# A change to a kernel

A Trainium2 kernel in raw Bass. Each change is traced through the code before it is run; then its result is given, and at the end why.

## The inputs

From the reference program:

~~~python
D_MODEL = 1024
BATCH = 1
SEQ = 512
DEPTH = 1
MEM_LEN = 256
RET_HEADS = 4
RET_HEAD_DIM = 128
RET_WIDTH = RET_HEADS * RET_HEAD_DIM
DIFF_HEADS = 4
DIFF_HALF_DIM = 64
DIFF_V_DIM = 2 * DIFF_HALF_DIM
DIFF_WIDTH = DIFF_HEADS * DIFF_V_DIM
MIX_WIDTH = RET_WIDTH + DIFF_WIDTH
IN_COLS = 4 * RET_WIDTH + 3 * DIFF_WIDTH
MEM_HEADS = 4
MEM_HEAD_DIM = D_MODEL // MEM_HEADS
D_FF = 2816
CHUNK = 128
Q_BLOCK = 128
EPS = 1e-6
NEG_BIG = -1e30
NEG_INF = -1e30
BIG = 1e30
NSA_HEADS = 16
NSA_GROUPS = 4
NSA_HPG = NSA_HEADS // NSA_GROUPS
NSA_DH = 64
NSA_SCALE = NSA_DH ** -0.5
CMP_BLOCK = 32
CMP_STRIDE = 16
CMP_HIDDEN = 128
SEL_BLOCK = 64
SEL_TOPK = 16
N_LOCAL_FORCED = 2
WINDOW = 512
SEL_QBLOCK = 32
WIN_QBLOCK = 128
ML_HEADS = 4
ML_DH = 128
ML_CHUNK = 64
CONV_WIDTH = 4
MEM_DH = 128
MEM_SCALE = MEM_DH ** -0.5
D_FF_2 = -(-8 * D_MODEL // (3 * 256)) * 256
N_BRANCH = 3
NSA_Q = NSA_HEADS * NSA_DH
NSA_KV = NSA_GROUPS * NSA_DH
ML_W = ML_HEADS * ML_DH
def setup_inputs(seed=0):
    out = dict(first_inputs(seed))
    for name, value in second_inputs(seed + 1).items():
        if name != "x":
            out[name + "_2"] = value
    return out
def setup_inputs(seed=0):
    import zlib
    import numpy as np
    out = dict(_drawn_inputs(seed))
    spreads = {}
    factors = {'norm_ffn1': 3.304,
     'ret_norm': 5.545,
     'diff_q_norm': 4.184,
     'diff_k_norm': 4.155,
     'diff_norm': 3.497,
     'norm_mem_q': 8.0,
     'norm_mem_kv': 8.0,
     'mem_q_norm': 8.0,
     'mem_k_norm': 8.0,
     'norm_ffn2': 6.054,
     'cmp_pe_k_2': 64.0,
     'ml_conv_b_2': 28.545,
     'g_mem_2': 5.377,
     'cmp_w1_k_2': 5.018,
     'cmp_w2_k_2': 5.064,
     'cmp_pe_v_2': 8.0,
     'ml_head_g_2': 8.0}
    for name, (base, spread) in spreads.items():
        noise = np.random.default_rng([zlib.crc32(name.encode()), seed]).standard_normal(out[name].shape)
        drawn = base * np.exp(spread * noise) if base else spread * noise
        out[name] = __import__('jax').numpy.asarray(drawn.astype(out[name].dtype))
    for name, factor in factors.items():
        out[name] = (out[name] * factor).astype(out[name].dtype)
    return out
~~~

## The kernel

This version passes the check below. Parts that the changes do not touch are left out, as marked.

~~~python
from contextlib import ExitStack, contextmanager
import numpy as np
import concourse.bass as bass
from concourse import mybir
F32 = mybir.dt.float32
ACT = mybir.ActivationFunctionType
ALU = mybir.AluOpType
AX = mybir.AxisListType
P = 128
D = 1024
T = 512
M = 256
KD = D // P
TT = T // P
MT = M // P
FF = 2816
KF = FF // P
KH = KF // 2
EPS = 1e-6
NEG = -1e30
HEADS = 4
CMP_L, CMP_S, CMP_N = 32, 16, 31
GROUPS = 4
LAM_INIT = 0.2
SLOTS = 6
G_FFN1, G_MIX, G_MEMQ, G_MEMKV, G_FFN2, G_OUT, G_PRE2, G_MEM2, G_POST2, G_PREF2, G_POSTF2 = range(0, 88, 8)
C_RET, C_DQ, C_DK, C_DN = 88, 89, 90, 91
C_MQ, C_MK = 92, 94
C_LAM = 96
C_HEAD = 100
C_HEADN = 11
C_GATEB = C_HEAD + HEADS * C_HEADN
C_PE = C_GATEB + 8
NPAR = C_PE + CMP_L
K_ID, K_ONE, K_BLK = 0, 128, 256
K_BASE = 384
K_CAUS = 0
K_CAUST = 512
K_CUM = 1024
K_CADD = 1536
K_CMUL = K_CADD + TT * CMP_N
K_SEL = K_CMUL + TT * CMP_N
NTAB = K_SEL + HEADS * P
NORM = dict(stats=1, free3=1, rcp=1, rinv=1, hs=KD)
SQUARES = dict(squares=KD, sums=KD, cleared=1)
CLEAR = dict(cleared=1)
RESCALE = dict(stats=1, free3=1, rcp=1, rinv=1, xs=KD, squares=KD, sums=KD, cleared=1)
FFN_UP = dict(products=4, free0=2, free1=2)
FFN_DOWN = dict(products=4, xs=2, squares=2, sums=2)
FFN_DOWN_Z = dict(products=4, free0=1, free1=1, squares=2, sums=2)
OUT_X = dict(products=4, xs=4, squares=4, sums=4)
OUT_Z = dict(products=4, free0=2, free1=2, squares=4, sums=4)
ADD_Z = dict(stats=1, free3=1, rcp=1, rinv=1, dve=KD, xs=KD, squares=KD, sums=KD, cleared=1)
ADD_Z_LAST = dict(stats=1, free3=1, rcp=1, rinv=1, dve=KD, xs=KD)
MEM_NORM = dict(stats=1, free3=1, rcp=1, rinv=1, mems=1)
RET = dict(products=4, free0=2, free1=1, free2=1, strips=1, scores=4, free4=2, free5=2, outs=1, free7=1,
           stats=2, free3=2, sqs=1, rcp=1, rinv=1, dve=1, cats=1)
LAM = dict(stats=1, free3=1, dve=3)
DIFF = dict(products=3, free0=1, free1=1, free2=1, strips=1, stats=3, free3=3, sqs=3, rcp=3, rinv=3,
            scores=8, free4=4, free5=4, negmax=8, exps=8, dve=16, probs=4, turned=4, free6=4,
            outs=1, free7=1, cats=1)
MEM1 = dict(products=6, free0=2, free1=2, free2=1, stats=2, free3=2, sqs=2, rcp=2, rinv=2, qks=4,
            scores=4, free4=2, free5=2, negmax=4, exps=4, dve=4, probs=4, turned=4, free6=4,
            outs=2, free7=2)
NJ = 32
NSA_PRE = dict(stats=1, free3=1, turned=1, free6=1)
NSA = dict(products=5, free0=2, free1=2, free2=1, heads=1, twins=1, stats=2, free3=2,
           scores=8 + NJ, free4=4 + NJ // 2, free5=4 + NJ // 2, cmps=4, negmax=NJ, exps=4 + NJ,
           dve=20 + NJ, probs=4 + NJ, turned=2 + 4 + NJ, free6=2 + 4 + NJ, outs=2, free7=2)
GATES = dict(gates=1, acts=5, free2=1, dve=4, stats=2, free3=2, turned=1, free6=1)
SPREAD = dict(scores=8, free4=4, free5=4)
ML = dict(products=4, free0=2, free1=1, free2=1, heads=1, dve=15, convs=2, exps=4, scores=4, free4=2,
          free5=2, outs=1, turned=1, free6=1, free7=1, sqs=1, stats=1, free3=1, rcp=1, rinv=1, cats=1)
MEM2 = dict(products=3, free0=1, free1=1, free2=1, scores=4, free4=2, free5=2, negmax=4, exps=4,
            dve=4, probs=4, turned=4, free6=4, outs=1, free7=1)
MERGE = dict(products=6, free0=3, free1=3, dve=2)
STREAM = [
# ... lines 78 to 86 left out
    def __init__(self):
        self.base = {**{f"free{b}": 1 for b in range(8)}, "cats": 1, "xs": 1}
        self.turn, self.events = None, {}
    def at(self, name, more=0):
        value = self.base.get(name, 0) + more
        if self.turn is not None and self.events.get(name, 0):
            value = self.turn * self.events[name] + value
        return value
    def past(self, events, turns=1):
        for name, k in events.items():
            self.base[name] = self.base.get(name, 0) + k * turns
        for slot in range(SLOTS):
            if slot in range(events.get("products", 0)):
                self.base[f"loads{slot}"] = self.base.get(f"loads{slot}", 0) + turns
    @contextmanager
    def turns(self, engine, turns, events):
        with engine.Fori(0, turns) as i:
            self.turn = i
            self.events = {**events, **{f"loads{s}": 1 for s in range(events["products"])}}
            yield i
        self.turn, self.events = None, {}
        self.past(events, turns)
def build(nc, xT, memT, mem2T, par, con, tab, headtab, w8, w11, w4, gatew, cmpw1, cmpw2, outT):
    with ExitStack() as ctx:
        def sb(name, *shape):
            return ctx.enter_context(nc.sbuf_tensor(name, [P, *shape], F32))
        def sem(name):
            return ctx.enter_context(nc.semaphore(name))
        bank = [ctx.enter_context(nc.psum_tensor(f"bank{b}", [P, 512], F32)) for b in range(8)]
# ... lines 116 to 121 left out
        params = sb("params", NPAR)
# ... lines 123 to 127 left out
        sq = sb("sq", 2, T)
        sqh = sb("sqh", 2, T)
        var = sb("var", T)
        rc = sb("rc", T)
        rinv = sb("rinv", T)
        silu = sb("silu", 3, T)
        qs = sb("qs", 2, T)
        ks = sb("ks", 2, T)
        vs = sb("vs", T)
        PT = sb("PT", TT, T)
        sc = sb("sc", 2, T)
        ex = sb("ex", 3, T)
        strip = sb("strip", T)
        lanes = sb("lanes", 64)
# ... lines 142 to 153 left out
        o_sb = sb("o_sb", 2, T)
# ... lines 155 to 164 left out
        le = lanes[:, 16:18]
        lprod = lanes[:, 18:20]
        maxs = lanes[:, 20:22]
        cmx, csum, cgate = lanes[:, 24:28], lanes[:, 28:32], lanes[:, 32:36]
        x_loaded = sem("x_loaded")
        params_loaded = sem("params_loaded")
        consts_loaded = sem("consts_loaded")
# ... lines 172 to 175 left out
        strips = sem("head_strip_loaded")
        twins = sem("key_twins_copied")
        stored = sem("stored")
        free = [sem(f"bank{b}_free") for b in range(8)]
        products = sem("panel_products")
        stats = sem("sums_over_partitions")
        scores = sem("scores_made")
        turned = sem("probs_turned")
        outs = sem("attention_out")
        gates_made = sem("gates_made")
        rcp = sem("reciprocal_mean_square")
        hs = sem("h_tiles")
        xs = sem("x_tiles")
        negmaxs = sem("negated_maxima")
        probs = sem("probabilities")
        cmps = sem("shifted_compressed_scores")
        cats = sem("head_outputs")
        mems = sem("memory_normed")
        qks = sem("queries_keys_normed")
        dves = sem("vector_steps")
        rinvs = sem("inverse_rms")
        squares = sem("squares")
        sqs = sem("head_squares")
# ... lines 199 to 201 left out
        sums = sem("square_sums")
        cleared = sem("sum_cleared")
        heads = sem("head_tables")
        zeros_set = sem("zeros_set")
        block = ctx.enter_context(nc.Block())
        @block.sync
        def _(sp):
            n = Counts()
            panel = {8: 0, KH: 0, 4: 0}
            source = {8: w8, KH: w11, 4: w4}
            before = 4
            for phase, (turns, events, ktiles) in enumerate(STREAM):
                c = len(ktiles)
                per = {k: ktiles.count(k) for k in set(ktiles)}
                first = 0
                if phase == 0:
                    for j in range(c):
                        sp.dma_start(slot[j][:, 0:8, :], w8[j]).then_inc(loaded[j], 16)
                    n.past(events)
                    panel[8] += c
                    first = 1
                with n.turns(sp, turns - first, events) as i:
                    for j, k in enumerate(ktiles):
                        sp.wait_ge(products, n.at("products", j + 1 - min(c, before)))
                        at = panel[k] + ktiles[:j].count(k) + i * per[k]
                        src = source[k][bass.ds(at, 1)].rearrange("a p k c -> p (a k) c")
                        sp.dma_start(slot[j][:, 0:k, :], src).then_inc(loaded[j], 16)
                for k in per:
                    panel[k] += per[k] * (turns - first)
                before = c
            n.past(ADD_Z_LAST)
            done = TOTAL["xs"] - KD
            for k in range(KD):
                sp.wait_ge(xs, done + k + 1)
                sp.dma_start(outT[k], x[:, k, :]).then_inc(stored, 16)
            sp.wait_ge(stored, 16 * KD)
        @block.gpsimd
        def _(pool):
            n = Counts()
            for z in (pc[:, :, :], hidv[:, :, :], vb[:, :, :], xp[:, :, 0:3]):
                last = pool.memset(z, 0.0)
            last.then_inc(zeros_set, 1)
            def clear_sum(stat):
                pool.wait_ge(stats, n.at("stats", stat))
                pool.memset(ssum[:, :], 0.0).then_inc(cleared, 1)
            def add_square(k, parity, width=T):
                pool.wait_ge(squares, n.at("squares", k + 1))
                pool.wait_ge(sums, n.at("sums", k))
                pool.tensor_tensor(ssum[:, 0:width], ssum[:, 0:width], sq[:, parity, 0:width],
                                   ALU.add).then_inc(sums, 1)
            def sum_tiles(stat, width=T):
                clear_sum(stat)
                pool.wait_ge(cleared, n.at("cleared", 1))
                for k in range(KD):
                    add_square(k, k % 2, width)
            def sum_in_turns(turns, events, per):
                with n.turns(pool, turns, events):
                    for k in range(per):
                        add_square(k, k % 2)
            def cleared_before_turns():
                clear_sum(0)
                n.past(CLEAR)
                pool.wait_ge(cleared, n.at("cleared"))
            def ffn(down, per):
                n.past(FFN_UP, KF // 2)
                cleared_before_turns()
                sum_in_turns(4, down, per)
# ... lines 269 to 314 left out
        def _(pe):
            n = Counts()
            def panel(j, out, moving, stationary_tokens=False, k0=0, ks_=KD, start=True, stop=True, ready=None):
                pe.wait_ge(loaded[j], 16 * n.at(f"loads{j}", 1))
                if stationary_tokens:
                    for t in range(moving.shape[2] // P):
                        for k in range(ks_):
                            mm = pe.matmul(out(t), moving[:, k, t * P:(t + 1) * P], slot[j][:, k, :],
                                           start=(k == 0), stop=(k == ks_ - 1))
                else:
                    for k in range(ks_):
                        if ready is not None:
                            pe.wait_ge(hs, ready - KD + k + 1)
                        mm = pe.matmul(out, slot[j][:, k, :], moving[:, k0 + k, :],
                                       start=(start and k == 0), stop=(stop and k == ks_ - 1))
                mm.then_inc(products, 1)
            def emptied(b, more=0):
                pe.wait_ge(free[b], n.at(f"free{b}", more))
            def stat(k, matrix, *sources):
                emptied(3, k)
                width = sources[0].shape[1]
                for a, s in enumerate(sources):
                    mm = pe.matmul(bank[3][:, 0:width], matrix, s, start=(a == 0),
                                   stop=(a == len(sources) - 1))
                mm.then_inc(stats, 1)
            def norm(width=T):
                pe.wait_ge(sums, n.at("sums"))
                stat(0, ones, ssum[:, 0:width])
# ... lines 343 to 359 left out
            def out_product(events, moving, ready_sem, ready):
                with n.turns(pe, 2, events):
                    for j in range(4):
                        if "xs" in events:
                            pe.wait_ge(xs, n.at("xs", j - 1))
                        else:
                            emptied(j % 2, j // 2)
                        pe.wait_ge(ready_sem, ready)
                        panel(j, bank[j % 2][:, :], moving)
            def scores_of(k, lhs, rhs, width):
                b = 4 + k % 2
                emptied(b, k // 2)
                for a in range(len(lhs)):
                    mm = pe.matmul(bank[b][:, 0:width], lhs[a], rhs[a], start=(a == 0), stop=(a == len(lhs) - 1))
                mm.then_inc(scores, 1)
            def turn_probs(k, tile, source, p):
                pe.wait_ge(probs, n.at("probs", p))
                emptied(6, k)
                for b in range(tile):
                    mm = pe.transpose(bank[6][:, b * P:(b + 1) * P], source[:, b * P:(b + 1) * P], ident)
                mm.then_inc(turned, 1)
            def causal_out(out, values, start=True):
                for j in range(TT):
                    mm = pe.matmul(out[:, j * P:T], values(j), PT[:, j, j * P:T], start=(start and j == 0),
                                   stop=(start and j == TT - 1), skip_group_check=not start)
                return mm
# ... lines 386 to 455 left out
            with n.turns(pe, HEADS, MEM1):
# ... lines 457 to 467 left out
                emptied(2)
                for c in range(2):
                    panel(4 + c, lambda t: bank[2][:, t * M + c * P:t * M + (c + 1) * P], memh, True)
                pe.wait_ge(qks, n.at("qks", 4))
                emptied(2, 1)
                for s in range(TT + 2):
                    if s < TT:
# ... lines 475 to 671 left out
        def _(act):
# ... lines 673 to 680 left out
            act.dma_start(w2[:, :], cmpw2).then_inc(cmp_loaded, 16)
            def square(k, parity, source, first=False):
                if not (first and k < 2):
                    act.wait_ge(sums, n.at("sums", k - 1))
                act.activation(sq[:, parity, 0:source.shape[1]], source, ACT.Square).then_inc(squares, 1)
            def root(k):
                act.wait_ge(rcp, n.at("rcp", k + 1))
                act.activation(rinv[:, :], rc[:, :], ACT.Sqrt).then_inc(rinvs, 1)
            def head_square(k, half, source, read):
                act.wait_ge(stats, n.at("stats", read))
                act.activation(sqh[:, half, 0:source.shape[1]], source, ACT.Square).then_inc(sqs, 1)
            def copy(out, source, b, scale=1.0):
                act.activation(out, source, ACT.Copy, scale=scale).then_inc(free[b], 1)
            def x_squares(turns, events, per):
                with n.turns(act, turns, events) as i:
                    for k in range(per):
                        act.wait_ge(xs, n.at("xs", k + 1))
                        square(k, k % 2, x[:, bass.ds(i * per + k, 1), :].rearrange("p a t -> p (a t)"))
            def z_squares(turns, events, per, z, panels_each):
                with n.turns(act, turns, events) as i:
                    for k in range(per):
                        b = k % 2
                        act.wait_ge(products, n.at("products", panels_each * (k + 1)))
                        square(k, k % 2, bank[b][:, :])
                        copy(z[:, bass.ds(i * per + k, 1), :].rearrange("p a t -> p (a t)"), bank[b][:, :], b)
            def norm():
                root(0)
                n.past(NORM)
            def ffn_up():
                with n.turns(act, KF // 2, FFN_UP):
                    for u in range(2):
                        act.wait_ge(products, n.at("products", 2 * u + 1))
                        act.wait_ge(free[1], n.at("free1", u - 1) if u else n.at("free1"))
                        act.activation(silu[:, u, :], bank[0][:, :], ACT.Silu).then_inc(free[0], 1)
            def ffn():
                ffn_up()
                n.past(CLEAR)
                x_squares(4, FFN_DOWN, 2)
                norm()
            def exponential(k, width):
                act.wait_ge(negmaxs, n.at("negmax", k + 1))
                act.activation(ex[:, k % 3, 0:width], sc[:, k % 2, 0:width], ACT.Exp, bias=negmax[:, k % 2:k % 2 + 1],
                               accum_out=esum[:, k % 3:k % 3 + 1]).then_inc(exps, 1)
            def place_turned(k, i, blocks):
                act.wait_ge(turned, n.at("turned", k + 1))
                copy(PT[:, 0:blocks, i * P:(i + 1) * P],
                     bank[6][:, 0:blocks * P].rearrange("p (a b) -> p a b", a=blocks), 6)
            act.wait_ge(x_loaded, 16)
            for k in range(KD):
                square(k, k % 2, x[:, k, :], first=True)
            n.past(SQUARES)
            norm()
# ... lines 733 to 737 left out
            def load_strip(i):
                act.wait_ge(cats, n.at("cats"))
                act.dma_start(strip[:, :], headtab[bass.ds(i, 1)].rearrange("a p t -> p (a t)")).then_inc(strips, 16)
            with n.turns(act, HEADS, RET) as i:
# ... lines 742 to 748 left out
                act.activation(silu[:, 0, :], bank[0][:, :], ACT.Silu).then_inc(free[0], 1)
                act.wait_ge(outs, n.at("outs", 1))
                copy(o_sb[:, 0, :], bank[7][:, :], 7)
                act.wait_ge(free[3], n.at("free3", 1))
                head_square(0, 0, o_sb[:, 1, :], 1)
                root(0)
            act.wait_ge(stats, n.at("stats", 1))
            act.activation(le, bank[3][:, 0:2], ACT.Exp).then_inc(free[3], 1)
            n.past(LAM)
            root(0)
            n.past(MEM_NORM)
            with n.turns(act, HEADS, DIFF) as i:
                load_strip(i + HEADS)
                for c in range(2):
                    act.wait_ge(products, n.at("products", c + 1))
                    head_square(c, c, bank[c][:, :], 0)
                root(0)
                root(1)
                act.wait_ge(products, n.at("products", 3))
                copy(vs[:, :], bank[2][:, :], 2)
                for s in range(8 + 4):
                    if s < 8:
                        exponential(s, (s // 2 + 1) * P)
                    if s >= 4 and s % 2 == 1:
                        i = (s - 4) // 2
                        place_turned(i, i, i + 1)
                act.wait_ge(outs, n.at("outs", 1))
                head_square(2, 0, bank[7][:, :], 2)
                root(2)
            n.past(CLEAR)
            x_squares(2, OUT_X, 4)
            norm()
            with n.turns(act, HEADS, MEM1) as i:
                for c in range(2):
                    act.wait_ge(products, n.at("products", c + 1))
                    act.wait_ge(stats, n.at("stats"))
                    mm = act.activation(sqh[:, c, :], bank[c][:, :], ACT.Square)
                mm.then_inc(sqs, 1)
                root(0)
                for c in range(2):
                    act.wait_ge(products, n.at("products", c + 3))
                    act.wait_ge(stats, n.at("stats", 1))
                    mm = act.activation(sqh[:, c, 0:M], bank[c][:, 0:M], ACT.Square)
                mm.then_inc(sqs, 1)
                root(1)
                act.wait_ge(products, n.at("products", 6))
                copy(vs[:, :], bank[2][:, :], 2)
                for s in range(TT + 2):
# ... lines 797 to 807 left out
            ffn_up()
            n.past(CLEAR)
            x_squares(4, FFN_DOWN, 2)
            root(0)
            for k in range(KD):
                act.wait_ge(xs, n.at("xs", k + 1))
                square(k, k % 2, x[:, k, :])
            n.past(RESCALE)
# ... lines 816 to 839 left out
            with n.turns(act, GROUPS, NSA) as i:
# ... lines 841 to 870 left out
                for s in range(NJ + 2):
# ... lines 872 to 879 left out
                    if s >= 3 and (s - 3) % 16 == 15:
                        pair = (s - 3) // 16
                        act.wait_ge(outs, n.at("outs", pair + 1))
                        copy(hid[:, bass.ds(i * 2 + pair, 1), :].rearrange("p a t -> p (a t)"), bank[7][:, :], 7)
                act.wait_ge(outs, n.at("outs", 2))
                copy(hid[:, bass.ds(i * 2 + 1, 1), :].rearrange("p a t -> p (a t)"), bank[7][:, :], 7)
            root(0)
            n.past(MEM_NORM)
            for s in range(8):
                act.wait_ge(scores, n.at("scores", s + 1))
# ... lines 890 to 892 left out
            with n.turns(act, HEADS, ML):
# ... lines 894 to 905 left out
                for j in range(TT):
                    act.wait_ge(dves, n.at("dve", 9 + j))
                    act.activation(hid[:, 18 + j, 0:T - j * P], hid[:, 18 + j, 0:T - j * P], ACT.Exp).then_inc(exps, 1)
                act.wait_ge(turned, n.at("turned", 1))
                act.activation(var[:, :], bank[6][:, :], ACT.Abs).then_inc(free[6], 1)
                act.wait_ge(free[7], n.at("free7", 1))
                head_square(0, 0, o_sb[:, 0, :], 0)
                root(0)
            with n.turns(act, HEADS, MEM2) as i:
                act.wait_ge(products, n.at("products", 1))
                copy(qs[:, 0, :], bank[0][:, :], 0, P ** -0.5)
# ... lines 917 to 927 left out
            with n.turns(act, KD, MERGE):
                for j in range(3):
                    act.wait_ge(products, n.at("products", 2 * j + 1))
                    act.wait_ge(free[1], n.at("free1", j) if j < 1 else n.at("free1", j - 1))
                    act.activation(silu[:, j, :], bank[0][:, :], ACT.Sigmoid).then_inc(free[0], 1)
            n.past(CLEAR)
            z_squares(2, OUT_Z, 4, hid, 1)
            root(0)
            for k in range(KD):
                act.wait_ge(xs, n.at("xs", k + 1))
                square(k, k % 2, x[:, k, :])
            n.past(ADD_Z)
            norm()
            ffn_up()
            n.past(CLEAR)
            z_squares(4, FFN_DOWN_Z, 2, big8, 2)
            root(0)
            n.past(ADD_Z_LAST)
        @block.vector
        def _(dve):
            n = Counts()
            def reciprocal_mean(k, r, scale, eps, width=T):
                dve.wait_ge(stats, n.at("stats", k + 1))
                dve.tensor_scalar(var[:, 0:width], bank[3][:, 0:width], scale, eps, ALU.mult, ALU.add).then_inc(free[3], 1)
                dve.wait_ge(free[3], n.at("free3", k + 1))
                dve.reciprocal(rc[:, 0:width], var[:, 0:width]).then_inc(rcp, 1)
                dve.wait_ge(rinvs, n.at("rinv", r + 1))
            def scaled(out, source, gain, width=T):
                return dve.scalar_tensor_tensor(out, source, gain, rinv[:, 0:width], ALU.mult, ALU.mult)
            def apply_norm(g):
                for k in range(KD):
                    scaled(h[:, k, :], x[:, k, :], params[:, g + k:g + k + 1]).then_inc(hs, 1)
            def norm(g):
                reciprocal_mean(0, 0, 1.0 / D, EPS)
                apply_norm(g)
                n.past(NORM)
            def tile(a, k):
                return a[:, bass.ds(k, 1), :].rearrange("p a t -> p (a t)")
            def ffn_up():
                with n.turns(dve, KF // 2, FFN_UP) as i:
                    for u in range(2):
                        dve.wait_ge(free[0], n.at("free0", u + 1))
                        dve.wait_ge(products, n.at("products", 2 * u + 2))
                        dve.tensor_tensor(tile(hid, i * 2 + u), silu[:, u, :], bank[1][:, :],
                                          ALU.mult).then_inc(free[1], 1)
            def ffn_down():
                n.past(CLEAR)
                with n.turns(dve, 4, FFN_DOWN) as i:
                    for u in range(2):
                        dve.wait_ge(products, n.at("products", 2 * u + 2))
                        dve.scalar_tensor_tensor(tile(x, i * 2 + u), bank[u][:, :], 0.5, tile(x, i * 2 + u),
                                                 ALU.mult, ALU.add).then_inc(xs, 1)
            def out_x():
                n.past(CLEAR)
                with n.turns(dve, 2, OUT_X) as i:
                    for k in range(4):
                        dve.wait_ge(products, n.at("products", k + 1))
                        dve.tensor_tensor(tile(x, i * 4 + k), bank[k % 2][:, :], tile(x, i * 4 + k),
                                          ALU.add).then_inc(xs, 1)
            def masked_scores(k, width, mask, b_more=0, s_more=0):
                b = 4 + k % 2
                dve.wait_ge(scores, n.at("scores", s_more + k + 1))
                dve.memset(lanes[:, 42:43], 0.0)
                dve.tensor_tensor_reduce(sc[:, k % 2, 0:width], bank[b][:, 0:width], mask, 1.0, -3e38,
                                         ALU.add, ALU.max, maxs[:, k % 2:k % 2 + 1]).then_inc(free[b], 1)
                dve.wait_ge(free[b], n.at(f"free{b}", b_more + k // 2 + 1))
                dve.tensor_scalar(negmax[:, k % 2:k % 2 + 1], maxs[:, k % 2:k % 2 + 1], -1.0, None,
                                  ALU.mult).then_inc(negmaxs, 1)
            def normalise(k, width, gate=None, d_more=0, e_more=0):
                dve.wait_ge(exps, n.at("exps", e_more + k + 1))
                dve.reciprocal(rsm[:, k % 3:k % 3 + 1], esum[:, k % 3:k % 3 + 1]).then_inc(dves, 1)
                dve.wait_ge(dves, n.at("dve", d_more + k + 1))
                e = ex[:, k % 3, 0:width]
                if gate is None:
                    dve.tensor_scalar(e, e, rsm[:, k % 3:k % 3 + 1], None, ALU.mult).then_inc(probs, 1)
                else:
                    dve.tensor_scalar(e, e, rsm[:, k % 3:k % 3 + 1], gate, ALU.mult, ALU.mult).then_inc(probs, 1)
# ... lines 1005 to 1015 left out
            with n.turns(dve, HEADS, RET) as i:
# ... lines 1017 to 1024 left out
                dve.wait_ge(stats, n.at("stats", 1))
                dve.wait_ge(free[7], n.at("free7", 1))
                dve.scalar_tensor_tensor(o_sb[:, 1, :], bank[3][:, :], -1.0 / P, o_sb[:, 0, :],
                                         ALU.mult, ALU.add).then_inc(free[3], 1)
                reciprocal_mean(1, 0, 1.0 / P, EPS)
                scaled(o_sb[:, 1, :], o_sb[:, 1, :], params[:, C_RET:C_RET + 1]).then_inc(dves, 1)
                dve.wait_ge(dves, n.at("dve", 1))
                dve.wait_ge(free[0], n.at("free0", 2))
                dve.tensor_tensor(tile(hid, i), o_sb[:, 1, :], silu[:, 0, :], ALU.mult).then_inc(cats, 1)
            dve.tensor_tensor(lprod[0:64, :], params[0:64, C_LAM:C_LAM + 2], params[0:64, C_LAM + 2:C_LAM + 4],
                              ALU.mult).then_inc(dves, 1)
            dve.tensor_scalar(dn_gain, params[:, C_DN:C_DN + 1], 1.0 - LAM_INIT, None, ALU.mult).then_inc(dves, 1)
            dve.wait_ge(free[3], n.at("free3", 1))
            dve.tensor_scalar(nlam, le[:, 1:2], le[:, 0:1], -LAM_INIT, ALU.subtract, ALU.add).then_inc(dves, 1)
            n.past(LAM)
            dve.wait_ge(dves, n.at("dve"))
            def norm_memory(g):
                reciprocal_mean(0, 0, 1.0 / D, EPS, M)
                for k in range(KD):
                    last = scaled(memh[:, k, :], memh[:, k, :], params[:, g + k:g + k + 1], M)
                last.then_inc(mems, 1)
                n.past(MEM_NORM)
            norm_memory(G_MEMKV)
            with n.turns(dve, HEADS, DIFF) as i:
                reciprocal_mean(0, 0, 1.0, 64 * EPS)
                scaled(qs[:, 0, :], bank[0][:, :], params[:, C_DQ:C_DQ + 1]).then_inc(free[0], 1)
                reciprocal_mean(1, 1, 1.0 / 64, EPS)
                scaled(ks[:, 0, :], bank[1][:, :], params[:, C_DK:C_DK + 1]).then_inc(free[1], 1)
                dve.wait_ge(strips, 16 * n.at("strips", 1))
                for s in range(8 + 1):
                    if s < 8:
                        width = (s // 2 + 1) * P
                        masked_scores(s, width, strip[:, T - width:T])
                    if s >= 1:
# ... lines 1059 to 1066 left out
                        else:
                            dve.tensor_scalar(r, r, nlam, None, ALU.mult).then_inc(dves, 1)
                            dve.wait_ge(dves, n.at("dve", 2 * a + 2))
                            dve.scalar_tensor_tensor(o_sb[:, row % 2, 0:width], e, r, ex[:, (a - 1) % 3, 0:width],
                                                     ALU.mult, ALU.add).then_inc(probs, 1)
                reciprocal_mean(2, 2, 1.0 / P, EPS)
                scaled(tile(hid, i + HEADS), bank[7][:, :], dn_gain).then_inc(free[7], 1)
                dve.wait_ge(free[7], n.at("free7", 1))
                dve.tensor_copy(lanes[:, 40:41], lanes[:, 8:9]).then_inc(cats, 1)
            out_x()
            norm(G_MEMQ)
            with n.turns(dve, HEADS, MEM1):
                reciprocal_mean(0, 0, 1.0, M * EPS)
                for c in range(2):
                    dve.wait_ge(sqs, n.at("sqs", 1))
                    scaled(qs[:, c, :], bank[c][:, :], params[:, C_MQ + c:C_MQ + c + 1]).then_inc(free[c], 1)
                dve.tensor_copy(lanes[:, 41:42], lanes[:, 8:9]).then_inc(qks, 2)
                reciprocal_mean(1, 1, 1.0 / M, EPS, M)
                for c in range(2):
                    scaled(ks[:, c, 0:M], bank[c][:, 0:M], params[:, C_MK + c:C_MK + c + 1], M).then_inc(free[c], 1)
                dve.tensor_copy(lanes[:, 41:42], lanes[:, 8:9]).then_inc(qks, 2)
                for s in range(TT + 1):
                    if s < TT:
                        masked_scores(s, M, no_mask)
# ... lines 1091 to 1093 left out
            norm(G_FFN2)
            ffn_up()
            ffn_down()
            reciprocal_mean(0, 0, 1.0 / D, EPS)
            for k in range(KD):
                scaled(x[:, k, :], x[:, k, :], params[:, G_OUT + k:G_OUT + k + 1]).then_inc(xs, 1)
            n.past(RESCALE)
            norm(G_PRE2)
# ... lines 1102 to 1173 left out
            with n.turns(dve, HEADS, ML) as i:
# ... lines 1175 to 1190 left out
                for j in range(TT):
# ... lines 1192 to 1194 left out
                    dve.scalar_tensor_tensor(PT[:, j, j * P:T], bank[b][:, 0:w], P ** -0.5, hid[:, 18 + j, 0:w],
                                             ALU.mult, ALU.mult).then_inc(free[b], 1)
                dve.wait_ge(free[6], n.at("free6", 1))
                dve.tensor_tensor(var[:, :], var[:, :], tile(emb, i), ALU.max).then_inc(dves, 1)
                dve.wait_ge(dves, n.at("dve", 13))
                dve.reciprocal(rc[:, :], var[:, :]).then_inc(dves, 1)
                dve.wait_ge(dves, n.at("dve", 14))
                dve.wait_ge(outs, n.at("outs", 1))
                dve.tensor_tensor(o_sb[:, 0, :], bank[7][:, :], rc[:, :], ALU.mult).then_inc(free[7], 1)
                reciprocal_mean(0, 0, 1.0 / P, EPS)
                scaled(o_sb[:, 1, :], o_sb[:, 0, :], hp[:, 10:11]).then_inc(dves, 1)
                dve.wait_ge(dves, n.at("dve", 15))
                dve.wait_ge(free[0], n.at("free0", 2))
                dve.tensor_tensor(tile(hid, i + 8), o_sb[:, 1, :], silu[:, 0, :], ALU.mult).then_inc(cats, 1)
            with n.turns(dve, HEADS, MEM2):
# ... lines 1210 to 1214 left out
            with n.turns(dve, KD, MERGE) as i:
# ... lines 1216 to 1223 left out
                dve.wait_ge(dves, n.at("dve", 1))
                dve.tensor_tensor(tile(big8, i), sc[:, 0, :], ex[:, 2, :], ALU.add).then_inc(dves, 1)
            def add_z(z, g, events):
                reciprocal_mean(0, 0, 1.0 / D, EPS)
                for k in range(KD + 1):
                    if k < KD:
                        scaled(z[:, k, :], z[:, k, :], params[:, g + k:g + k + 1]).then_inc(dves, 1)
                    if k >= 1:
                        dve.wait_ge(dves, n.at("dve", k))
                        dve.tensor_tensor(x[:, k - 1, :], x[:, k - 1, :], z[:, k - 1, :], ALU.add).then_inc(xs, 1)
                n.past(events)
# ... lines 1235 to 1242 left out
TOTAL = {"xs": 1 + 2 * 8 + 2 * 8 + 8 + 8 + 8}
def _panels(np_, w, cols, k0=0, k1=None):
    w = w[k0:k1]
    a = w.reshape(w.shape[0] // P, P, w.shape[1])
    return [np_.ascontiguousarray(a[:, :, c].transpose(1, 0, 2)) for c in cols]
# ... lines 1248 to 1272 left out
def kernel(**inputs):
# ... lines 1274 to 1277 left out
    I = {k: _np.asarray(v) for k, v in inputs.items()}
    def W(name):
        return I[name][0]
    def cols(start, width=P):
        return slice(start, start + width)
    def two(a, b, width=64):
        return _np.r_[a:a + width, b:b + width]
    w8, w11, w4 = [], [], []
    def ffn(w1, w3, w2, off3=0):
        for f in range(KF):
            w8.extend(_panels(_np, w1, [cols(f * P)]))
            w8.extend(_panels(_np, w3, [cols(off3 + f * P)]))
        for m in range(KD):
            for half in range(2):
                w11.extend(_panels(_np, w2, [cols(m * P)], half * KH * P, (half + 1) * KH * P))
# ... lines 1293 to 1307 left out
        def kv(b):
            return kv0 + b * 256 + g * 64
# ... lines 1310 to 1359 left out
    args = [nc.dram_tensor(k, a.shape, _mybir.dt.from_np(a.dtype), kind="ExternalInput").ap() for k, a in arrays.items()]
    args.append(nc.dram_tensor("outT", (KD, P, T), _mybir.dt.float32, kind="ExternalOutput").ap())
# ... lines 1362 to 1365 left out
~~~

## The check

Each version is built for the chip and then run in the instruction-level simulator with its race detector on. The run must end, and the outputs must be finite and agree with the reference within bounds. A version can fail by a data race, a semaphore race, a deadlock, NaN or inf, wrong values, a read of memory that it has not written, or a refusal by the build. The simulator fills memory that was never written with NaN and refuses most reads of bytes that still belong to an earlier tile. The race detector takes semaphore waits and drains, with what follows from them, as order. Queue order serves between TensorE's matmuls and transposes, except in the row-tile case below; on another engine it does not order a compute instruction's write after an earlier compute instruction's read, whatever the distance. It also counts as data races, when nothing orders them, two engines on one PSUM bank and 32-partition quadrant, reads included; two matmuls from different row tiles of one tiling mode into one bank and quadrant; and two Pool instructions in which different Q7 cores both read or both write the same 16 partitions, the cores being counted from each operand's start partition. A wait on an engine's compute instruction covers its earlier compute instructions. Most reads of SBUF or PSUM bytes last written under another tensor's name are refused, padding included.

## Change 1, to the kernel above

~~~diff
--- before.py
+++ after.py
@@ -41,25 +41,25 @@
 K_CMUL = K_CADD + TT * CMP_N
 K_SEL = K_CMUL + TT * CMP_N
 NTAB = K_SEL + HEADS * P
-NORM = dict(stats=1, free3=1, rcp=1, rinv=1, hs=KD)
+NORM = dict(stats=1, free3=1, rinv=1, hs=KD)
 SQUARES = dict(squares=KD, sums=KD, cleared=1)
 CLEAR = dict(cleared=1)
-RESCALE = dict(stats=1, free3=1, rcp=1, rinv=1, xs=KD, squares=KD, sums=KD, cleared=1)
+RESCALE = dict(stats=1, free3=1, rinv=1, xs=KD, squares=KD, sums=KD, cleared=1)
 FFN_UP = dict(products=4, free0=2, free1=2)
 FFN_DOWN = dict(products=4, xs=2, squares=2, sums=2)
 FFN_DOWN_Z = dict(products=4, free0=1, free1=1, squares=2, sums=2)
 OUT_X = dict(products=4, xs=4, squares=4, sums=4)
 OUT_Z = dict(products=4, free0=2, free1=2, squares=4, sums=4)
-ADD_Z = dict(stats=1, free3=1, rcp=1, rinv=1, dve=KD, xs=KD, squares=KD, sums=KD, cleared=1)
-ADD_Z_LAST = dict(stats=1, free3=1, rcp=1, rinv=1, dve=KD, xs=KD)
-MEM_NORM = dict(stats=1, free3=1, rcp=1, rinv=1, mems=1)
+ADD_Z = dict(stats=1, free3=1, rinv=1, dve=KD, xs=KD, squares=KD, sums=KD, cleared=1)
+ADD_Z_LAST = dict(stats=1, free3=1, rinv=1, dve=KD, xs=KD)
+MEM_NORM = dict(stats=1, free3=1, rinv=1, mems=1)
 RET = dict(products=4, free0=2, free1=1, free2=1, strips=1, scores=4, free4=2, free5=2, outs=1, free7=1,
-           stats=2, free3=2, sqs=1, rcp=1, rinv=1, dve=1, cats=1)
+           stats=2, free3=2, sqs=1, rinv=1, dve=1, cats=1)
 LAM = dict(stats=1, free3=1, dve=3)
-DIFF = dict(products=3, free0=1, free1=1, free2=1, strips=1, stats=3, free3=3, sqs=3, rcp=3, rinv=3,
+DIFF = dict(products=3, free0=1, free1=1, free2=1, strips=1, stats=3, free3=3, sqs=3, rinv=3,
             scores=8, free4=4, free5=4, negmax=8, exps=8, dve=16, probs=4, turned=4, free6=4,
             outs=1, free7=1, cats=1)
-MEM1 = dict(products=6, free0=2, free1=2, free2=1, stats=2, free3=2, sqs=2, rcp=2, rinv=2, qks=4,
+MEM1 = dict(products=6, free0=2, free1=2, free2=1, stats=2, free3=2, sqs=2, rinv=2,
             scores=4, free4=2, free5=2, negmax=4, exps=4, dve=4, probs=4, turned=4, free6=4,
             outs=2, free7=2)
 NJ = 32
@@ -70,7 +70,7 @@
 GATES = dict(gates=1, acts=5, free2=1, dve=4, stats=2, free3=2, turned=1, free6=1)
 SPREAD = dict(scores=8, free4=4, free5=4)
 ML = dict(products=4, free0=2, free1=1, free2=1, heads=1, dve=15, convs=2, exps=4, scores=4, free4=2,
-          free5=2, outs=1, turned=1, free6=1, free7=1, sqs=1, stats=1, free3=1, rcp=1, rinv=1, cats=1)
+          free5=2, outs=1, turned=1, free6=1, free7=1, sqs=1, stats=1, free3=1, rinv=1, cats=1)
 MEM2 = dict(products=3, free0=1, free1=1, free2=1, scores=4, free4=2, free5=2, negmax=4, exps=4,
             dve=4, probs=4, turned=4, free6=4, outs=1, free7=1)
 MERGE = dict(products=6, free0=3, free1=3, dve=2)
@@ -128,8 +128,7 @@
         sq = sb("sq", 2, T)
         sqh = sb("sqh", 2, T)
         var = sb("var", T)
-        rc = sb("rc", T)
-        rinv = sb("rinv", T)
+        rinv = sb("rinv", 2, T)
         silu = sb("silu", 3, T)
         qs = sb("qs", 2, T)
         ks = sb("ks", 2, T)
@@ -165,6 +164,7 @@
         le = lanes[:, 16:18]
         lprod = lanes[:, 18:20]
         maxs = lanes[:, 20:22]
+        eps_1, eps_64, eps_m = lanes[:, 48:49], lanes[:, 49:50], lanes[:, 50:51]
         cmx, csum, cgate = lanes[:, 24:28], lanes[:, 28:32], lanes[:, 32:36]
         x_loaded = sem("x_loaded")
         params_loaded = sem("params_loaded")
@@ -183,7 +183,6 @@
         turned = sem("probs_turned")
         outs = sem("attention_out")
         gates_made = sem("gates_made")
-        rcp = sem("reciprocal_mean_square")
         hs = sem("h_tiles")
         xs = sem("x_tiles")
         negmaxs = sem("negated_maxima")
@@ -191,7 +190,6 @@
         cmps = sem("shifted_compressed_scores")
         cats = sem("head_outputs")
         mems = sem("memory_normed")
-        qks = sem("queries_keys_normed")
         dves = sem("vector_steps")
         rinvs = sem("inverse_rms")
         squares = sem("squares")
@@ -240,6 +238,8 @@
             n = Counts()
             for z in (pc[:, :, :], hidv[:, :, :], vb[:, :, :], xp[:, :, 0:3]):
                 last = pool.memset(z, 0.0)
+            for e, value in ((eps_1, EPS), (eps_64, 64 * EPS), (eps_m, M * EPS)):
+                last = pool.memset(e, value)
             last.then_inc(zeros_set, 1)
             def clear_sum(stat):
                 pool.wait_ge(stats, n.at("stats", stat))
@@ -468,7 +468,8 @@
                 emptied(2)
                 for c in range(2):
                     panel(4 + c, lambda t: bank[2][:, t * M + c * P:t * M + (c + 1) * P], memh, True)
-                pe.wait_ge(qks, n.at("qks", 4))
+                for c in range(2):
+                    emptied(c, 2)
                 emptied(2, 1)
                 for s in range(TT + 2):
                     if s < TT:
@@ -683,9 +684,13 @@
                 if not (first and k < 2):
                     act.wait_ge(sums, n.at("sums", k - 1))
                 act.activation(sq[:, parity, 0:source.shape[1]], source, ACT.Square).then_inc(squares, 1)
-            def root(k):
-                act.wait_ge(rcp, n.at("rcp", k + 1))
-                act.activation(rinv[:, :], rc[:, :], ACT.Sqrt).then_inc(rinvs, 1)
+            def root(k, stat, scale, eps, width=T):
+                if k:
+                    act.wait_ge(rinvs, n.at("rinv", k))
+                act.wait_ge(stats, n.at("stats", stat + 1))
+                act.activation(var[:, 0:width], bank[3][:, 0:width], ACT.Ln, scale=scale, bias=eps).then_inc(free[3], 1)
+                act.wait_ge(free[3], n.at("free3", stat + 1))
+                act.activation(rinv[:, k % 2, 0:width], var[:, 0:width], ACT.Exp, scale=-0.5).then_inc(rinvs, 1)
             def head_square(k, half, source, read):
                 act.wait_ge(stats, n.at("stats", read))
                 act.activation(sqh[:, half, 0:source.shape[1]], source, ACT.Square).then_inc(sqs, 1)
@@ -704,7 +709,7 @@
                         square(k, k % 2, bank[b][:, :])
                         copy(z[:, bass.ds(i * per + k, 1), :].rearrange("p a t -> p (a t)"), bank[b][:, :], b)
             def norm():
-                root(0)
+                root(0, 0, 1.0 / D, eps_1)
                 n.past(NORM)
             def ffn_up():
                 with n.turns(act, KF // 2, FFN_UP):
@@ -726,6 +731,7 @@
                 copy(PT[:, 0:blocks, i * P:(i + 1) * P],
                      bank[6][:, 0:blocks * P].rearrange("p (a b) -> p a b", a=blocks), 6)
             act.wait_ge(x_loaded, 16)
+            act.wait_ge(zeros_set, 1)
             for k in range(KD):
                 square(k, k % 2, x[:, k, :], first=True)
             n.past(SQUARES)
@@ -751,19 +757,20 @@
                 copy(o_sb[:, 0, :], bank[7][:, :], 7)
                 act.wait_ge(free[3], n.at("free3", 1))
                 head_square(0, 0, o_sb[:, 1, :], 1)
-                root(0)
+                root(0, 1, 1.0 / P, eps_1)
             act.wait_ge(stats, n.at("stats", 1))
             act.activation(le, bank[3][:, 0:2], ACT.Exp).then_inc(free[3], 1)
             n.past(LAM)
-            root(0)
+            root(0, 0, 1.0 / D, eps_1, M)
             n.past(MEM_NORM)
+            act.wait_ge(mems, n.at("mems"))
             with n.turns(act, HEADS, DIFF) as i:
                 load_strip(i + HEADS)
                 for c in range(2):
                     act.wait_ge(products, n.at("products", c + 1))
                     head_square(c, c, bank[c][:, :], 0)
-                root(0)
-                root(1)
+                root(0, 0, 1.0, eps_64)
+                root(1, 1, 1.0 / 64, eps_1)
                 act.wait_ge(products, n.at("products", 3))
                 copy(vs[:, :], bank[2][:, :], 2)
                 for s in range(8 + 4):
@@ -774,7 +781,7 @@
                         place_turned(i, i, i + 1)
                 act.wait_ge(outs, n.at("outs", 1))
                 head_square(2, 0, bank[7][:, :], 2)
-                root(2)
+                root(2, 2, 1.0 / P, eps_1)
             n.past(CLEAR)
             x_squares(2, OUT_X, 4)
             norm()
@@ -784,13 +791,13 @@
                     act.wait_ge(stats, n.at("stats"))
                     mm = act.activation(sqh[:, c, :], bank[c][:, :], ACT.Square)
                 mm.then_inc(sqs, 1)
-                root(0)
+                root(0, 0, 1.0, eps_m)
                 for c in range(2):
                     act.wait_ge(products, n.at("products", c + 3))
                     act.wait_ge(stats, n.at("stats", 1))
                     mm = act.activation(sqh[:, c, 0:M], bank[c][:, 0:M], ACT.Square)
                 mm.then_inc(sqs, 1)
-                root(1)
+                root(1, 1, 1.0 / M, eps_1, M)
                 act.wait_ge(products, n.at("products", 6))
                 copy(vs[:, :], bank[2][:, :], 2)
                 for s in range(TT + 2):
@@ -808,7 +815,7 @@
             ffn_up()
             n.past(CLEAR)
             x_squares(4, FFN_DOWN, 2)
-            root(0)
+            root(0, 0, 1.0 / D, eps_1)
             for k in range(KD):
                 act.wait_ge(xs, n.at("xs", k + 1))
                 square(k, k % 2, x[:, k, :])
@@ -883,7 +890,7 @@
                         copy(hid[:, bass.ds(i * 2 + pair, 1), :].rearrange("p a t -> p (a t)"), bank[7][:, :], 7)
                 act.wait_ge(outs, n.at("outs", 2))
                 copy(hid[:, bass.ds(i * 2 + 1, 1), :].rearrange("p a t -> p (a t)"), bank[7][:, :], 7)
-            root(0)
+            root(0, 0, 1.0 / D, eps_1, M)
             n.past(MEM_NORM)
             for s in range(8):
                 act.wait_ge(scores, n.at("scores", s + 1))
@@ -910,7 +917,7 @@
                 act.activation(var[:, :], bank[6][:, :], ACT.Abs).then_inc(free[6], 1)
                 act.wait_ge(free[7], n.at("free7", 1))
                 head_square(0, 0, o_sb[:, 0, :], 0)
-                root(0)
+                root(0, 0, 1.0 / P, eps_1)
             with n.turns(act, HEADS, MEM2) as i:
                 act.wait_ge(products, n.at("products", 1))
                 copy(qs[:, 0, :], bank[0][:, :], 0, P ** -0.5)
@@ -932,7 +939,7 @@
                     act.activation(silu[:, j, :], bank[0][:, :], ACT.Sigmoid).then_inc(free[0], 1)
             n.past(CLEAR)
             z_squares(2, OUT_Z, 4, hid, 1)
-            root(0)
+            root(0, 0, 1.0 / D, eps_1)
             for k in range(KD):
                 act.wait_ge(xs, n.at("xs", k + 1))
                 square(k, k % 2, x[:, k, :])
@@ -941,24 +948,20 @@
             ffn_up()
             n.past(CLEAR)
             z_squares(4, FFN_DOWN_Z, 2, big8, 2)
-            root(0)
+            root(0, 0, 1.0 / D, eps_1)
             n.past(ADD_Z_LAST)
         @block.vector
         def _(dve):
             n = Counts()
-            def reciprocal_mean(k, r, scale, eps, width=T):
-                dve.wait_ge(stats, n.at("stats", k + 1))
-                dve.tensor_scalar(var[:, 0:width], bank[3][:, 0:width], scale, eps, ALU.mult, ALU.add).then_inc(free[3], 1)
-                dve.wait_ge(free[3], n.at("free3", k + 1))
-                dve.reciprocal(rc[:, 0:width], var[:, 0:width]).then_inc(rcp, 1)
+            def inverse_rms(r=0):
                 dve.wait_ge(rinvs, n.at("rinv", r + 1))
-            def scaled(out, source, gain, width=T):
-                return dve.scalar_tensor_tensor(out, source, gain, rinv[:, 0:width], ALU.mult, ALU.mult)
+            def scaled(out, source, gain, width=T, r=0):
+                return dve.scalar_tensor_tensor(out, source, gain, rinv[:, r % 2, 0:width], ALU.mult, ALU.mult)
             def apply_norm(g):
                 for k in range(KD):
                     scaled(h[:, k, :], x[:, k, :], params[:, g + k:g + k + 1]).then_inc(hs, 1)
             def norm(g):
-                reciprocal_mean(0, 0, 1.0 / D, EPS)
+                inverse_rms()
                 apply_norm(g)
                 n.past(NORM)
             def tile(a, k):
@@ -1026,7 +1029,7 @@
                 dve.wait_ge(free[7], n.at("free7", 1))
                 dve.scalar_tensor_tensor(o_sb[:, 1, :], bank[3][:, :], -1.0 / P, o_sb[:, 0, :],
                                          ALU.mult, ALU.add).then_inc(free[3], 1)
-                reciprocal_mean(1, 0, 1.0 / P, EPS)
+                inverse_rms()
                 scaled(o_sb[:, 1, :], o_sb[:, 1, :], params[:, C_RET:C_RET + 1]).then_inc(dves, 1)
                 dve.wait_ge(dves, n.at("dve", 1))
                 dve.wait_ge(free[0], n.at("free0", 2))
@@ -1039,17 +1042,17 @@
             n.past(LAM)
             dve.wait_ge(dves, n.at("dve"))
             def norm_memory(g):
-                reciprocal_mean(0, 0, 1.0 / D, EPS, M)
+                inverse_rms()
                 for k in range(KD):
                     last = scaled(memh[:, k, :], memh[:, k, :], params[:, g + k:g + k + 1], M)
                 last.then_inc(mems, 1)
                 n.past(MEM_NORM)
             norm_memory(G_MEMKV)
             with n.turns(dve, HEADS, DIFF) as i:
-                reciprocal_mean(0, 0, 1.0, 64 * EPS)
+                inverse_rms()
                 scaled(qs[:, 0, :], bank[0][:, :], params[:, C_DQ:C_DQ + 1]).then_inc(free[0], 1)
-                reciprocal_mean(1, 1, 1.0 / 64, EPS)
-                scaled(ks[:, 0, :], bank[1][:, :], params[:, C_DK:C_DK + 1]).then_inc(free[1], 1)
+                inverse_rms(1)
+                scaled(ks[:, 0, :], bank[1][:, :], params[:, C_DK:C_DK + 1], r=1).then_inc(free[1], 1)
                 dve.wait_ge(strips, 16 * n.at("strips", 1))
                 for s in range(8 + 1):
                     if s < 8:
@@ -1069,22 +1072,19 @@
                             dve.wait_ge(dves, n.at("dve", 2 * a + 2))
                             dve.scalar_tensor_tensor(o_sb[:, row % 2, 0:width], e, r, ex[:, (a - 1) % 3, 0:width],
                                                      ALU.mult, ALU.add).then_inc(probs, 1)
-                reciprocal_mean(2, 2, 1.0 / P, EPS)
+                inverse_rms(2)
                 scaled(tile(hid, i + HEADS), bank[7][:, :], dn_gain).then_inc(free[7], 1)
                 dve.wait_ge(free[7], n.at("free7", 1))
                 dve.tensor_copy(lanes[:, 40:41], lanes[:, 8:9]).then_inc(cats, 1)
             out_x()
             norm(G_MEMQ)
             with n.turns(dve, HEADS, MEM1):
-                reciprocal_mean(0, 0, 1.0, M * EPS)
+                inverse_rms()
                 for c in range(2):
-                    dve.wait_ge(sqs, n.at("sqs", 1))
                     scaled(qs[:, c, :], bank[c][:, :], params[:, C_MQ + c:C_MQ + c + 1]).then_inc(free[c], 1)
-                dve.tensor_copy(lanes[:, 41:42], lanes[:, 8:9]).then_inc(qks, 2)
-                reciprocal_mean(1, 1, 1.0 / M, EPS, M)
+                inverse_rms(1)
                 for c in range(2):
-                    scaled(ks[:, c, 0:M], bank[c][:, 0:M], params[:, C_MK + c:C_MK + c + 1], M).then_inc(free[c], 1)
-                dve.tensor_copy(lanes[:, 41:42], lanes[:, 8:9]).then_inc(qks, 2)
+                    scaled(ks[:, c, 0:M], bank[c][:, 0:M], params[:, C_MK + c:C_MK + c + 1], M, r=1).then_inc(free[c], 1)
                 for s in range(TT + 1):
                     if s < TT:
                         masked_scores(s, M, no_mask)
@@ -1094,7 +1094,7 @@
             norm(G_FFN2)
             ffn_up()
             ffn_down()
-            reciprocal_mean(0, 0, 1.0 / D, EPS)
+            inverse_rms()
             for k in range(KD):
                 scaled(x[:, k, :], x[:, k, :], params[:, G_OUT + k:G_OUT + k + 1]).then_inc(xs, 1)
             n.past(RESCALE)
@@ -1197,11 +1197,11 @@
                 dve.wait_ge(free[6], n.at("free6", 1))
                 dve.tensor_tensor(var[:, :], var[:, :], tile(emb, i), ALU.max).then_inc(dves, 1)
                 dve.wait_ge(dves, n.at("dve", 13))
-                dve.reciprocal(rc[:, :], var[:, :]).then_inc(dves, 1)
+                dve.reciprocal(ex[:, 0, :], var[:, :]).then_inc(dves, 1)
                 dve.wait_ge(dves, n.at("dve", 14))
                 dve.wait_ge(outs, n.at("outs", 1))
-                dve.tensor_tensor(o_sb[:, 0, :], bank[7][:, :], rc[:, :], ALU.mult).then_inc(free[7], 1)
-                reciprocal_mean(0, 0, 1.0 / P, EPS)
+                dve.tensor_tensor(o_sb[:, 0, :], bank[7][:, :], ex[:, 0, :], ALU.mult).then_inc(free[7], 1)
+                inverse_rms()
                 scaled(o_sb[:, 1, :], o_sb[:, 0, :], hp[:, 10:11]).then_inc(dves, 1)
                 dve.wait_ge(dves, n.at("dve", 15))
                 dve.wait_ge(free[0], n.at("free0", 2))
@@ -1224,7 +1224,7 @@
                 dve.wait_ge(dves, n.at("dve", 1))
                 dve.tensor_tensor(tile(big8, i), sc[:, 0, :], ex[:, 2, :], ALU.add).then_inc(dves, 1)
             def add_z(z, g, events):
-                reciprocal_mean(0, 0, 1.0 / D, EPS)
+                inverse_rms()
                 for k in range(KD + 1):
                     if k < KD:
                         scaled(z[:, k, :], z[:, k, :], params[:, g + k:g + k + 1]).then_inc(dves, 1)
~~~

### Trace

1. The hunks, in order.
 - Event tables: `rcp` leaves every dict and `qks` leaves `MEM1`.
 - Buffers: `rc` [512] goes and `rinv` becomes [2, 512], so the SBUF total is unchanged.
 - `eps_1`, `eps_64`, `eps_m` name `lanes[:, 48:51]`; semaphores `rcp` and `qks` go.
 - Pool: three memsets are added before `zeros_set` is incremented.
 - PE, MEM1: `qks` is replaced by `emptied(0, 2)` and `emptied(1, 2)`.
 - ACT: `root` reads bank 3 by Ln into `var`, increments `free[3]`, then Exp with scale -0.5 writes `rinv[:, k % 2]`. All call sites gain arguments, and waits on `zeros_set` and `mems` are added.
 - DVE: `reciprocal_mean` becomes `inverse_rms`, which is a wait on `rinvs`. `scaled` gains `r`. MEM1 loses a `sqs` wait and two dummy copies. ML puts its reciprocal in `ex[:, 0, :]`.

2. Arithmetic. exp(-0.5 ln(scale·s + eps)) equals 1/sqrt(scale·s + eps). The Trainium skill page "ScalarE: Activation LUTs" states that the scale and bias apply before the function, as `func(scale * in + bias)`. The pairs match the removed ones:
 - norm: 1/D with EPS.
 - RET: 1/P with EPS.
 - DIFF: 1.0 with 64·EPS, then 1/64 with EPS, then 1/P with EPS.
 - MEM1: 1.0 with 256·EPS, then 1/256 with EPS at width 256.
 - ML: 1/P with EPS.
 The argument is at least about 1e-6, so Ln stays finite. That page also says that shipped exp is off by up to 165 ULP, about 2e-5 relative, which is small for an output bound.

3. Are the eps bytes written before their first read? Pool's `last` is now the third eps memset and carries `zeros_set`. ACT runs `act.wait_ge(zeros_set, 1)` before any square, hence before any `root`. That wait covers the earlier Pool memsets too. The printed uses of `lanes` are 8, 16 to 21, 24 to 35 and 40 to 42, none of them 48 to 50. The aliases in lines 155 to 164 are left out, so a collision there cannot be excluded.

4. Inside `root`, is Ln to Exp ordered? Ln increments `free[3]`, and then `act.wait_ge(free[3], n.at("free3", stat + 1))`. The base of free3 is 1, so with nothing past and stat 0 the wait is for 2, which is Ln's own increment. RET passes stat=1: DVE's mean subtraction makes 2 and Ln makes 3, and the wait is for 1+1+1 = 3 in turn 0. Turn 3 adds 3·2, giving 9. The two engines' increments are chained: ACT waits for free3 at 1 more, squares, PE makes stats 2, then Ln runs. No semaphore race follows.

5. Is `var` overwritten by a later Ln while an earlier Exp still reads it? Queue order does not settle a write after a read.
 - k = 1 and 2: `if k: act.wait_ge(rinvs, n.at("rinv", k))`. DIFF waits for rinv 1, then 2, past the base; MEM1 waits for 1.
 - RET, turn to turn: the `free[3]` wait before `head_square` is met by a DVE instruction issued after the last turn's `inverse_rms`.
 - RET to memory norm: ACT waits for the LAM stats. PE's sum needs `lprod`, which DVE writes after its last RET wait on `rinvs`. The PE wait itself is in left-out lines, but that product must have been ordered for the base version.
 - Memory norm to DIFF: the added `act.wait_ge(mems, n.at("mems"))`, with mems at 1.
 - DIFF, turn to turn: `load_strip` waits for `cats`, whose base 1 plus turn covers all earlier turns.
 - MEM1: `exponential` waits on `negmaxs`, incremented by DVE after both `inverse_rms` calls.
 - FFN with `x_squares`, RESCALE and ADD_Z: the `xs` waits come from DVE after its `rinvs` wait.

6. Does ACT overwrite a `rinv` slot that DVE still reads?
 - DIFF: k=0 uses slot 0, k=1 slot 1, k=2 slot 0 again. Before `root(2)`, ACT has waited for eight negated maxima, which DVE makes after `scaled(qs...)` and `scaled(ks...)`. The turn's last read, `scaled(tile(hid, i + HEADS)...)`, precedes `cats`, which `load_strip` waits for.
 - MEM1 turn 0: slot 0 was last read by `apply_norm`. The squares wait on products, and those panels read `h`, whose eight tiles come from that loop. Turn 3 is covered by turn 2's negmax waits.
 - Memory norm: `last.then_inc(mems, 1)` sits on the eighth scaled tile, and ACT waits for it before DIFF's root.
 - RESCALE to the next norm: the loop ends on `n.at("xs", 8)`, the eighth scaling. ADD_Z's eighth `xs` follows all eight scalings.
 - Second memory norm: ML's root follows the `free[7]` wait, met by a later DVE instruction.
 Each reader is closed by a wait.

7. Does dropping DVE's waits on `stats`, `free3` and `sqs` lose an order? `rinvs` comes from Exp, after Ln's wait on stats, after the squares in ACT's queue. In MEM1 ACT squares banks 0 and 1, and DVE then reads them. The rinvs wait covers both squares, so no two engines share a bank unordered. RET's in-place write of `o_sb[:, 1, :]` follows ACT's square of it by the same chain. While DVE reads banks 0 and 1 in DIFF, ACT's Ln reads bank 3, a different bank.

8. Is bank 3 safe? PE's `stat(k)` waits through `emptied(3, k)`. In DIFF the second sum needs free3 at base+1, which is `root(0)`'s Ln. That Ln waits only for stats 1, so no cycle forms. Ln may read PSUM on ACT and writes SBUF.

9. PE in MEM1 after `qks`. `n.at("free0", 2)` is turn·2 + base + 2. With base B, turn 0 waits for B+2: the first increment is `qs`, the second `ks`. Turn 3 waits for B+8. Waiting on banks 0 and 1 covers `qs[:, 0]`, `qs[:, 1]`, `ks[:, 0]` and `ks[:, 1]`. The old `qks` 4 needed the same second sum before this point, so the new wait adds no circular demand.

10. Widths. MEM1 writes `rinv[:, 1, 0:256]` and reads it with `M, r=1`. The memory norm writes and reads 256 of slot 0. Full-width reads follow full-width writes. `scaled(..., M, r=1)` puts M in `width`.

11. ML. ACT's Abs writes `var`, DVE takes the max after `free[6]`, and the reciprocal writes `ex[:, 0, :]` at dve 14 after the wait for 13. The product reads it after the wait for 14 and increments `free[7]`. ACT waits for `free[7]` before root's Ln overwrites `var`, which covers the reciprocal's read. MEM2's exponentials write `ex` later on ACT, after that same wait. Earlier `ex` readers on PE in NSA precede ML's matmul whose `turned` feeds `free[6]`. Any other ML uses of `ex` or `var` would lie in left-out lines.

12. Memory-norm wait as a hang? `mems` needs only DVE's `rinvs` wait, already met by the root before it. ACT's `zeros_set` wait depends on unconditional Pool memsets. Neither can stick.

13. Weighing. No fault appears in the printed lines. The riskiest new access is the memory-norm read of `rinv` slot 0 beside DIFF's first root, closed by `act.wait_ge(mems, n.at("mems"))`. The remaining doubt is lanes 48 to 50 and hidden uses of `var` or `ex`. The forecast is that the version passes.

Verdict before the run: it passes the check (chance of passing: 85 in 100).

### Result

The version passed the check.

## Why change 1 passed

A near version failed with a data race:

~~~text
RaceCondition: Single-core race (core 0)
WRITE(rinv) without proper synchronization with prior op READ(rinv) which is DVE instruction #89, but this WRITE is only synchronized with DVE instructions through #79.
Prior Instruction I-5135 : DVE TensorScalarPtr out=[dt.float32@memh_set+1792:[[2048, 128], [1, 256]]] in=[dt.float32@memh_set+1792:[[2048, 128], [1, 256]], dt.float32@params_set+31:[[184, 128], [1, 1]], dt.float32@rinv_set:[[1024, 128], [1, 256]]] op0=AluOpType.mult reverse0=False op1=AluOpType.mult reverse1=False apply_transpose=False is_tensor_scalar_addr=False is_scalar_tensor_tensor=True is_tensor_tensor_scan=False negate_second_output=False  update:S[memory_normed]++1
[cut]
~~~

From that version to this one (the hunks that bear on the fault; 4 others are left out):

~~~diff
--- before.py
+++ after.py
@@ -686,4 +686,6 @@
                 act.activation(sq[:, parity, 0:source.shape[1]], source, ACT.Square).then_inc(squares, 1)
             def root(k, stat, scale, eps, width=T):
+                if k:
+                    act.wait_ge(rinvs, n.at("rinv", k))
                 act.wait_ge(stats, n.at("stats", stat + 1))
                 act.activation(var[:, 0:width], bank[3][:, 0:width], ACT.Ln, scale=scale, bias=eps).then_inc(free[3], 1)
@@ -762,4 +764,5 @@
             root(0, 0, 1.0 / D, eps_1, M)
             n.past(MEM_NORM)
+            act.wait_ge(mems, n.at("mems"))
             with n.turns(act, HEADS, DIFF) as i:
                 load_strip(i + HEADS)
~~~

The weakest place is the hand-over from the first memory norm to the differential heads. DVE reads `rinv` slot 0 in eight `scaled(memh[:, k, :], ...)` instructions, and ACT's next `root(0, 0, 1.0, eps_64)` writes that slot. The wait on `rinvs` orders Exp before those reads, but nothing in it orders the reads before the next Exp. `load_strip` waits for `cats` made by RET, and the other printed waits before that root do not name the memory tiles. `act.wait_ge(mems, n.at("mems"))` closes it, since `last.then_inc(mems, 1)` sits on the eighth read and a wait covers earlier instructions of that engine.

The near version lacked that wait. Its message names the eighth read: `memh_set+1792` is 7·256, `params_set+31` is `G_MEMKV` 24 plus 7, and the update is `memory_normed`. The write was synchronized with DVE only through #79, while the read is #89. The write itself is cut; it is likely the Exp of the first DIFF root. The rule, that a write after another engine's read needs a wait reaching that read, comes from the check and the message.

The near diff also adds `if k: act.wait_ge(rinvs, n.at("rinv", k))`, which orders one root's Exp before the next Ln overwrites `var`. No printed message isolates that line.

On a chip. No chip run of this version is shown, and a pass in the simulator leaves that open.

The trace in hindsight. The forecast was right. Step 6 decided it, with the `mems` line, which step 5 also lists.

Step 4 is false in "the wait is for 1+1+1 = 3 in turn 0" and "giving 9": the first `norm()` has already passed one `free3`, so the values are at least 4 and 10, more with the left-out calls. Step 5 is false in "whose base 1 plus turn": four RET turns have passed, so the `cats` base in DIFF is 5. Neither changes the order found.

Steps 3, 5 and 11 leaned on left-out lines: the other `lanes` aliases, PE's LAM product, and other uses of `var` and `ex`. The pass settles these for the simulator.

To carry over. When a producer moves to another engine and rewrites a shared scale buffer, check at each phase change that a wait of the writer reaches the reader's last read, directly or through another engine, by a semaphore carried by that read or by a later compute instruction or drain of the reader's engine; the reader's wait on the producer gives only the opposite order.
